# A change to a kernel

A Trainium2 kernel in Tile for eight cores. Each change is traced through the code before it is run; then its result is given, and at the end why.

## The inputs

From the reference program:

~~~python
D_MODEL = 1024
BATCH = 1
SEQ = 256
DEPTH = 1
DEC_BATCH = 1
DEC_SEQ = 256
PAST_LEN = 128
N_MOD = 6
D_SGU = D_MODEL
CHUNK = 128
SGU_HEADS = D_SGU // 128
SGU_HEAD_DIM = D_SGU // SGU_HEADS
D_POOL = D_MODEL
POOL_WINDOWS = (2, 4, 8, 16)
POOL_GROUPS = len(POOL_WINDOWS)
POOL_GROUP_DIM = D_POOL // POOL_GROUPS
N_BRANCH = 2
D_IN = 2 * D_SGU + D_POOL + N_BRANCH * D_MODEL
N_GROUPS = 4
EXPERTS_PER_GROUP = 8
N_EXPERTS = N_GROUPS * EXPERTS_PER_GROUP
TOP_K = 2
D_EXPERT = D_MODEL // 2
EXPERT_BLOCK = 128
ALPHA = (2.0 * DEPTH) ** 0.25
BETA = (8.0 * DEPTH) ** -0.25
LN_EPS = 1e-5
kernel_name = "hybrid_sgu_pool_hmoe_encoder"
_drawn_inputs = setup_float32
def setup_float32(seed: int = 0) -> dict:
    key = jax.random.key(0)
    ks = jax.random.split(key, 32)
    def nrm(k, shape, scale):
        return jax.random.normal(k, shape, jnp.float32) * scale
    L, D = DEPTH, D_MODEL
    return {
        "x_prompt": nrm(ks[0], (BATCH, SEQ, D), 1.0),
        "x_sample": nrm(ks[1], (DEC_BATCH, DEC_SEQ, D), 1.0),
        "c_prompt": nrm(ks[2], (BATCH, D), 1.0),
        "c_sample": nrm(ks[3], (DEC_BATCH, D), 1.0),
        "w_mod": nrm(ks[4], (L, D, N_MOD * D), 0.5 * D ** -0.5),
        "b_mod": nrm(ks[5], (L, N_MOD * D), 0.01),
        "w_in": nrm(ks[6], (L, D, D_IN), D ** -0.5),
        "b_in": nrm(ks[7], (L, D_IN), 0.01),
        "w_spatial": nrm(ks[8], (L, SGU_HEADS, CHUNK, CHUNK), CHUNK ** -0.5),
        "b_spatial": 1.0 + nrm(ks[9], (L, SGU_HEADS, CHUNK), 0.1),
        "sgu_g": 1.0 + nrm(ks[10], (L, D_SGU), 0.05),
        "sgu_b": nrm(ks[11], (L, D_SGU), 0.01),
        "w_pool": nrm(ks[12], (L, POOL_GROUPS, POOL_GROUP_DIM, POOL_GROUP_DIM), POOL_GROUP_DIM ** -0.5),
        "pool_scale": 1.0 + nrm(ks[13], (L, D_POOL), 0.05),
        "w_branch_a": nrm(ks[14], (L, D_SGU, D), D_SGU ** -0.5),
        "w_branch_b": nrm(ks[15], (L, D_POOL, D), D_POOL ** -0.5),
        "w_out": nrm(ks[16], (L, D, D), BETA * D ** -0.5),
        "ln1_g": 1.0 + nrm(ks[17], (L, D), 0.05),
        "ln1_b": nrm(ks[18], (L, D), 0.01),
        "w_router_group": nrm(ks[19], (L, D, N_GROUPS), D ** -0.5),
        "b_router_group": nrm(ks[20], (L, N_GROUPS), 0.01),
        "w_router_expert": nrm(ks[21], (L, D, N_EXPERTS), D ** -0.5),
        "b_router_expert": nrm(ks[22], (L, N_EXPERTS), 0.01),
        "w_exp_gate": nrm(ks[23], (L, N_EXPERTS, D, D_EXPERT), D ** -0.5),
        "w_exp_up": nrm(ks[24], (L, N_EXPERTS, D, D_EXPERT), D ** -0.5),
        "w_exp_down": nrm(ks[25], (L, N_EXPERTS, D_EXPERT, D), BETA * D_EXPERT ** -0.5),
        "ln2_g": 1.0 + nrm(ks[26], (L, D), 0.05),
        "ln2_b": nrm(ks[27], (L, D), 0.01),
    }
def setup_float32(seed=0):
    import zlib
    import numpy as np
    out = dict(_drawn_inputs(seed))
    spreads = {}
    factors = {'b_mod': 8.0,
     'b_in': 8.0,
     'b_spatial': 8.0,
     'sgu_g': 22.994,
     'sgu_b': 64.0,
     'pool_scale': 8.0,
     'ln1_b': 5.219,
     'b_router_group': 57.491,
     'b_router_expert': 51.264,
     'ln2_b': 6.241}
    for name, (base, spread) in spreads.items():
        noise = np.random.default_rng([zlib.crc32(name.encode()), seed]).standard_normal(out[name].shape)
        drawn = base * np.exp(spread * noise) if base else spread * noise
        out[name] = __import__('jax').numpy.asarray(drawn.astype(out[name].dtype))
    for name, factor in factors.items():
        out[name] = (out[name] * factor).astype(out[name].dtype)
    return out
def setup_inputs():
    return {k: jnp.asarray(v).astype(jnp.bfloat16) for k, v in setup_float32(0).items()}
~~~

## The kernel

This version passes the check below. Parts that the changes do not touch are left out, as marked.

~~~python
import numpy as np
import ml_dtypes
import concourse.bass as bass
from concourse import mybir
BF = mybir.dt.bfloat16
F32 = mybir.dt.float32
U32 = mybir.dt.uint32
ALU = mybir.AluOpType
ACT = mybir.ActivationFunctionType
AX = mybir.AxisListType
GROUPS = [list(range(8))]
ALL = ("core_a", "core_b", "hbm")
ALPHA = 2.0 ** 0.25
EPS = 1e-5
CAP = 128
SLOTS = 4 * CAP
def input_shard_spec():
    return {
        "x_prompt": (None, ALL, None),
        "x_sample": (None, ALL, None),
        "c_prompt": (None, ALL),
        "c_sample": (None, ALL),
        "w_mod": (None, ALL, None),
        "w_spatial": (None, ALL, None, None),
        "b_spatial": (None, ALL, None),
        "sgu_g": (None, ALL),
        "sgu_b": (None, ALL),
        "w_branch_a": (None, None, ALL),
        "w_branch_b": (None, None, ALL),
    }
def _consts():
    p = np.arange(128)
    ident = np.eye(128, dtype=np.float32)
    pair = 0.5 * (p[:, None] % 64 == p[None, :] % 64)
    tri = (p[:, None] < 64) & (p[:, None] < (p[None, :] % 64))
    onesh = np.repeat((p[:, None] < 64), 128, axis=1)
    c1 = np.concatenate([ident, pair, tri, onesh], axis=1).astype(ml_dtypes.bfloat16)
    mt = np.zeros((4, 256, 256), np.float32)
    for gi, w in enumerate((2, 4, 8, 16)):
        for t in range(256):
            lo = max(t - w // 2, 0)
            hi = min(t + (w - 1 - w // 2), 255)
            mt[gi, lo : hi + 1, t] = 1.0 / (hi - lo + 1)
# ... lines 44 to 46 left out
def kernel(tc, ins, outs):
    nc = tc.nc
    PE, DVE, AC, POOL, SP = nc.tensor, nc.vector, nc.scalar, nc.gpsimd, nc.sync
# ... lines 50 to 55 left out
    with es:
        es.enter_context(tc.manual_schedule(engines={
            mybir.EngineType.PE, mybir.EngineType.DVE, mybir.EngineType.Activation, mybir.EngineType.Pool, mybir.EngineType.SP}))
        sb = es.enter_context(tc.tile_pool(name="sb", bufs=1))
        psp = es.enter_context(tc.tile_pool(name="ps", bufs=1, space=bass.MemoryType.PSUM))
        SHARE = dict(
            xs2="R2x", hT="R3", mT="P2",
            xrec="A", frec="A", dall="C", xg="C", fs="C", aall="D", oh="D", y="D",
            wmod="WM", h2all="WM", win="W2", orec="W2", wout="WO", wlast="WO",
            wpl="P1", h2T="P1", wpT="P2", stm="P2", tA="R", r1="R", r2="R", tB="R2", h2f="R2",
            wbb="R3", iota_s="R3", wba="R4", x1="R4", wpb="R5", wrow="R5", xn="S1", h2b="S1",
            dT="S3", mg="S3", zp="S4", aT="S4", xs="S2", o="S2",
        )
        def T(shape, dt=F32, name=None):
            return sb.tile(list(shape), dt, name=name, tag=SHARE.get(name, name))
        def PS(name, dt=F32, shape=None, tag="ps", bufs=8):
            return psp.tile(shape or ([128, 512] if dt == F32 else [128, 1024]), dt, name=name, tag=tag, bufs=bufs)
        F16 = mybir.dt.float16
        cT = T([128, 2], BF, "cT")
        xt = T([128, 512], BF, "xt")
        c1 = T([128, 512], BF, "c1")
        wmod = T([128, 6144], BF, "wmod")
        ones1 = T([1, 128], BF, "ones1")
        DVE.memset(ones1[:], 1.0)
        actw = T([1, 128], F32, "actw")
        zeros1 = T([1, 128], BF, "zeros1")
        DVE.memset(zeros1[:], 0.0)
        SP.dma_start(out=cT[:, 0:1], in_=ins["c_prompt"].rearrange("o p -> p o"))
        SP.dma_start(out=cT[:, 1:2], in_=ins["c_sample"].rearrange("o p -> p o"))
        for h in range(2):
            for s, nm in enumerate(("x_prompt", "x_sample")):
                AC.dma_start(out=xt[h * 64 + s * 32 : h * 64 + s * 32 + 32, :], in_=ins[nm][0, :, h * 512 : (h + 1) * 512])
        AC.dma_start(out=c1[:], in_=c1_d[:, :])
        AC.activation(actw[:], ones1[:], ACT.Gelu_apprx_tanh)
        for i in range(2):
            SP.dma_start(out=wmod[:, 1024 * i : 1024 * i + 1024], in_=ins["w_mod"][0, :, 1024 * i : 1024 * i + 1024])
        win = T([128, 5, 8, 128], BF, "win")
        winv = ins["w_in"][0].rearrange("(k p) (m c) -> m p k c", p=128, m=5)
        def load_win(m, n=4):
            w = 8 // n
            return [SP.dma_start(out=win[:, m, w * i : w * i + w], in_=winv[m][:, w * i : w * i + w, bass.ds(pid * 128, 128)]) for i in range(n)]
        rows = T([64, 128], BF, "rows")
        SP.dma_start(out=rows[0:48, :], in_=ins["b_mod"][0].rearrange("(a b) -> a b", b=128))
        SP.dma_start(out=rows[48:53, :], in_=ins["b_in"][0].rearrange("(m c) -> m c", m=5)[:, bass.ds(pid * 128, 128)])
        SP.dma_start(out=rows[53:61, :], in_=ins["pool_scale"][0].rearrange("(a b) -> a b", b=128))
        rv = T([1, 384], BF, "rv")
        SP.dma_start(out=rv[:, 256:384], in_=ins["b_spatial"][0])
        SP.dma_start(out=rv[:, 0:128], in_=ins["b_in"][0:1, bass.ds(1024 + pid * 128, 128)])
        SP.dma_start(out=rv[:, 128:256], in_=ins["b_in"][0:1, bass.ds(2048 + pid * 128, 128)])
        wsp = T([128, 128], BF, "wsp")
        sgb = T([128, 2, 128], BF, "sgb")
# ... lines 107 to 111 left out
        lnp = T([128, 4, 512], BF, "lnp")
        wrg = T([128, 2, 16], BF, "wrg")
        wre = T([128, 2, 128], BF, "wre")
        rbr = T([1, 36], BF, "rbr")
        wg, wu, wd = [], [], []
        for e in range(4):
            wg.append(T([128, 2, 4, 512], BF, f"wg{e}")[:])
            if e < 3:
                wu.append(T([128, 2, 4, 512], BF, f"wu{e}")[:])
                wd.append(T([128, 4, 1024], BF, f"wd{e}")[:])
        def later_loads_1():
            r = load_win(0) + load_win(3) + load_win(4)
            SP.dma_start(out=mt[:], in_=mt_d[bass.ds(pid // 2, 1)].rearrange("g p a t -> p (g a) t"))
            SP.dma_start(out=wsp[:], in_=ins["w_spatial"][0, 0])
            SP.dma_start(out=sgb[:, 0], in_=ins["sgu_g"][0:1, :].broadcast_to([128, 128]))
            SP.dma_start(out=sgb[:, 1], in_=ins["sgu_b"][0:1, :].broadcast_to([128, 128]))
            for i in range(8):
                SP.dma_start(out=wmod[:, 2048 + 512 * i : 2560 + 512 * i], in_=ins["w_mod"][0, :, 2048 + 512 * i : 2560 + 512 * i])
            for g in range(4):
                SP.dma_start(out=wpl[:, g], in_=ins["w_pool"][0, g].rearrange("(a p) c -> p a c", p=128))
            for w_, nm in ((wbb, "w_branch_b"), (wba, "w_branch_a")):
                for i in range(4):
                    SP.dma_start(out=w_[:, 2 * i : 2 * i + 2], in_=ins[nm][0].rearrange("(k p) c -> p k c", p=128)[:, 2 * i : 2 * i + 2])
            for k in range(8):
                for c in range(2):
                    SP.dma_start(out=wout[:, k, c * 512 : c * 512 + 512], in_=ins["w_out"][0, k * 128 : (k + 1) * 128, c * 512 : c * 512 + 512])
            for i, nm in enumerate(("ln1_g", "ln1_b", "ln2_g", "ln2_b")):
                for h in range(2):
                    SP.dma_start(out=lnp[h * 64 : (h + 1) * 64, i], in_=ins[nm][0:1, h * 512 : (h + 1) * 512].broadcast_to([64, 512]))
            SP.dma_start(out=wrg[:], in_=ins["w_router_group"][0].rearrange("(h p j) c -> p h (j c)", p=128, j=4))
            SP.dma_start(out=wre[:], in_=ins["w_router_expert"][0].rearrange("(h p j) c -> p h (j c)", p=128, j=4))
            SP.dma_start(out=rbr[:, 0:4], in_=ins["b_router_group"][0:1, :])
            SP.dma_start(out=rbr[:, 4:36], in_=ins["b_router_expert"][0:1, :])
            for e in range(4):
                load_gu(wg[e], "w_exp_gate", e)
                if e < 3:
                    load_gu(wu[e], "w_exp_up", e)
                    load_dn(wd[e], e)
            return r
        def load_gu(t_, nm, e):
            v = ins[nm][0][bass.ds(pid + 8 * e, 1)].rearrange("e (h p j) f -> p (e h) (j f)", p=128, j=4)
            tv = t_.rearrange("p h j f -> p h (j f)")
            for h in range(2):
                for a in range(0, 2048, 512):
                    SP.dma_start(out=tv[:, h, a : a + 512], in_=v[:, h, a : a + 512])
        def load_dn(t_, e):
            v = ins["w_exp_down"][0][bass.ds(pid + 8 * e, 1)].rearrange("e (p c) f -> p (e c f)", c=4)
            tv = t_.rearrange("p c f -> p (c f)")
            for a in range(0, 4096, 512):
                SP.dma_start(out=tv[:, a : a + 512], in_=v[:, a : a + 512])
        xrec = T([128, 2, 8, 8, 32], BF, "xrec")
        mod1_rec = T([128, 8, 32], F32, "mod1_rec")
# ... lines 164 to 172 left out
        X_X, X_M1, X_M2, X_V, X_D, X_A, X_MG, X_X2 = range(8)
        def allgather(cc, i, dst, src):
            inc = cc.remote_dma_broadcast_einops(dst, src, remote_sem=cc.sems[i], repeat="R p f -> S p R f")
            cc.wait_inc(cc.sems[i], inc, acquire=[dst])
        def alltoall(cc, i, dst, src):
            inc = cc.remote_dma_broadcast_einops(dst, src, remote_sem=cc.sems[i], rearrange="R p S f -> S p R f")
            cc.wait_inc(cc.sems[i], inc, acquire=[dst])
        ident = c1[:, 0:128]
        tri = c1[:, 256:384]
        onesh = c1[:, 384:512]
        identf = T([128, 128], F32, "identf")
        pairf = T([128, 128], F32, "pairf")
        ident16 = T([64, 64], F16, "ident16")
        ones1f = T([1, 128], F32, "ones1f")
        DVE.memset(ones1f[:], 1.0)
        epsr = T([1, 2], F32, "epsr")
        DVE.memset(epsr[:, 0:1], 0.0)
        DVE.memset(epsr[:, 1:2], EPS)
        mhalf = T([128, 4], F32, "mhalf")
        DVE.memset(mhalf[:], -0.5)
        z32 = T([128, 32], BF, "z32")
        DVE.memset(z32[:], 0.0)
        lgp = T([128, 8], F32, "lgp")
        DVE.memset(lgp[:, 4:8], -3.0e38)
        iota_p = T([128, 4], F32, "iota_p")
        POOL.iota(iota_p[:], pattern=[[CAP, 4]], base=0, channel_multiplier=1, allow_small_or_imprecise_dtypes=True)
        iota8t = T([128, 8], F32, "iota8t")
        POOL.iota(iota8t[:], pattern=[[1, 8]], base=0, channel_multiplier=0, allow_small_or_imprecise_dtypes=True)
        iota8 = iota8t[:]
        iota_e = T([128, 4], F32, "iota_e")
        POOL.iota(iota_e[:], pattern=[[CAP, 4]], base=1, channel_multiplier=0, allow_small_or_imprecise_dtypes=True)
        iota_s = T([128, SLOTS], F16, "iota_sx")
        POOL.iota(iota_s[:], pattern=[[1, SLOTS]], base=0, channel_multiplier=0, allow_small_or_imprecise_dtypes=True)
        def warm(n):
            pz = PS("pz")
            for i in range(n):
                PE.matmul(pz[:], ident, c1[:], start=True, stop=True)
        nm_ = T([128, 1], F32, "nm_")
        def nmean2():
            return nm_[:]
        def pair_stats(src, nm, between=None):
            pm = PS(nm + "_pm")
            PE.matmul(pm[:, 0:2], ones1f[:], epsr[:], start=True, stop=False)
            st = T([128, 6], F32, nm + "_st")
            DVE.bn_stats(out=st[:], in_=src)
            mv = T([128, 2], F32, nm + "_mv")
            DVE.bn_aggr(out=mv[:], in_=st[:])
            PE.matmul(pm[:, 0:2], pairf[:], mv[:], start=False, stop=True)
            if between is not None:
                between()
            mean = T([128, 2], F32, nm + "_mean")
            DVE.tensor_copy(out=mean[:], in_=pm[:, 0:2])
            dm = T([128, 1], F32, nm + "_dm")
            DVE.tensor_tensor(out=dm[:], in0=mv[:, 0:1], in1=mean[:, 0:1], op=ALU.subtract)
            var = T([128, 1], F32, nm + "_var")
            DVE.scalar_tensor_tensor(out=var[:], in0=dm[:], scalar=dm[:], in1=mean[:, 1:2], op0=ALU.mult, op1=ALU.add)
            rstd = T([128, 1], F32, nm + "_rstd")
            POOL.tensor_tensor(out=rstd[:], in0=var[:], in1=mhalf[:, 0:1], op=ALU.pow)
            if between is not None:
                DVE.tensor_scalar(out=nm_[:], in0=mean[:, 0:1], scalar1=-1.0, scalar2=None, op0=ALU.mult)
            return mean[:, 0:1], rstd[:]
# ... lines 234 to 236 left out
        silc = T([128, 2], BF, "silc")
        DVE.scalar_tensor_tensor(out=sc_f[:], in0=th[:], scalar=1.0, in1=cT[:], op0=ALU.add, op1=ALU.mult)
        DVE.tensor_scalar(out=silc[:], in0=sc_f[:], scalar1=0.5, scalar2=None, op0=ALU.mult)
        AC.copy(pairf[:], c1[:, 128:256])
        pm1 = PS("mod1_ps")
        for m in range(16):
            PE.matmul(pm1[:, 2 * m : 2 * m + 2], wmod[:, m * 128 : (m + 1) * 128], silc[:], start=True, stop=True)
        mean0, rstd0 = pair_stats(xt[:], "l0")
        part1 = T([128, 32], F32, "part1")
        p1 = AC.copy(part1[:], pm1[:, 0:32])
        allgather(cc, X_M1, mod1_rec[:], part1[:])
        for d in load_win(1, 2) + load_win(2, 2):
            tc.add_manual_dep(d.ins, p1.ins.name, mybir.DependencyInfo(mybir.DependencyClass.Sync, mybir.DependencyReason.DATA), reason="order")
        xn = T([128, 512], BF, "xn")
        DVE.tensor_scalar(out=xn[:], in0=xt[:], scalar1=mean0, scalar2=rstd0, op0=ALU.subtract, op1=ALU.mult)
        pcol = PS("pcol", BF)
        PE.transpose(pcol[:, 0:61], rows[0:61, :], c1[0:61, 0:61])
        pxt = PS("pxt", BF)
        for j in range(4):
            PE.transpose(pxt[:, j * 128 : (j + 1) * 128], xn[:, j * 128 : (j + 1) * 128], ident)
        xnT = T([128, 2, 8, 32], BF, "xnT")
        DVE.tensor_copy(out=xnT[:].rearrange("p s c t -> p c s t"), in_=pxt[:, 0:512].rearrange("p (c s t) -> p c s t", c=8, s=2))
        col = T([128, 61], F32, "col")
        AC.copy(col[:], pcol[:, 0:61])
        bcol = T([128, 2], F32, "bcol")
        AC.mul(bcol[:], col[:, 51:53], 0.5)
        mod1f = T([128, 16, 2], F32, "mod1f")
        DVE.tensor_reduce(out=mod1f[:].rearrange("p a b -> p (a b)"), in_=mod1_rec[:].rearrange("p r c -> p c r"), axis=AX.X, op=ALU.add)
        mod1 = T([128, 2, 2, 8], BF, "mod1")
        for i in range(2):
            for h in range(2):
                DVE.tensor_tensor(out=mod1[:, i].rearrange("p s (j h) -> p h j s", h=2)[:, h], in0=mod1f[:, i * 8 + 4 * h : i * 8 + 4 * h + 4],
                                  in1=col[:, i * 8 + 4 * h : i * 8 + 4 * h + 4].unsqueeze(2).broadcast_to([128, 4, 2]), op=ALU.add)
        xs = T([128, 2, 8, 32], BF, "xs")
        for s in range(2):
            scv = mod1[:, 1, s].unsqueeze(2).broadcast_to([128, 8, 32])
            shv = mod1[:, 0, s].unsqueeze(2).broadcast_to([128, 8, 32])
            DVE.scalar_tensor_tensor(out=xs[:, s], in0=scv, scalar=1.0, in1=xnT[:, s], op0=ALU.add, op1=ALU.mult)
            last = DVE.tensor_tensor(out=xs[:, s], in0=xs[:, s], in1=shv, op=ALU.add)
            allgather(cc, X_X if s == 0 else X_X2, xrec[:, s].rearrange("p r c t -> p r (c t)"), xs[:, s].rearrange("p c t -> p (c t)"))
        DVE.tensor_copy(out=identf[:], in_=ident)
        DVE.tensor_copy(out=ident16[:], in_=c1[0:64, 0:64])
        for d in later_loads_1():
            tc.add_manual_dep(d.ins, last.ins.name, mybir.DependencyInfo(mybir.DependencyClass.Sync, mybir.DependencyReason.DATA), reason="order")
        warm(10)
        gv = T([128, 4, 128], BF, "gv")
        zp = T([128, 4, 128], BF, "zp")
# ... lines 284 to 299 left out
        gt = T([128, 2, 512], BF, "gt")
        def proj(m):
            ps = PS("pug")
            for s in range(2):
                for k in range(8):
                    PE.matmul(ps[:, s * 256 : (s + 1) * 256], win[:, m, k], xrec[:, s, :, 2 * (k % 4) + k // 4, :], start=(k == 0), stop=(k == 7))
            if m == 0:
                AC.activation(uT[:], ps[:], ACT.Gelu_apprx_tanh, bias=col[:, 48:49])
            else:
                AC.activation(gt[:, m - 3], ps[:], ACT.Tanh, bias=bcol[:, m - 3 : m - 2], scale=0.5)
# ... lines 310 to 315 left out
        DVE.tensor_copy(out=dT[:], in_=pd[:])
# ... lines 317 to 320 left out
        DVE.tensor_copy(out=wsT[:], in_=pws[:, 0:128])
# ... lines 322 to 330 left out
        DVE.tensor_reduce(out=mu[:], in_=vr[:, :, :, 0].rearrange("p r t -> p t r"), axis=AX.X, op=ALU.add)
        DVE.tensor_scalar(out=mu[:], in0=mu[:], scalar1=0.125, scalar2=None, op0=ALU.mult)
        dmu = T([128, 8, 4], F32, "dmu")
        DVE.tensor_tensor(out=dmu[:], in0=vr[:, :, :, 0], in1=mu[:].unsqueeze(1).broadcast_to([128, 8, 4]), op=ALU.subtract)
        DVE.tensor_tensor(out=dmu[:], in0=dmu[:], in1=dmu[:], op=ALU.mult)
        DVE.tensor_tensor(out=dmu[:], in0=dmu[:], in1=vr[:, :, :, 1], op=ALU.add)
        rs = T([128, 4], F32, "rs")
        DVE.tensor_reduce(out=rs[:], in_=dmu[:].rearrange("p r t -> p t r"), axis=AX.X, op=ALU.add)
        DVE.tensor_scalar(out=rs[:], in0=rs[:], scalar1=0.125, scalar2=EPS, op0=ALU.mult, op1=ALU.add)
        POOL.tensor_tensor(out=rs[:], in0=rs[:], in1=mhalf[:], op=ALU.pow)
# ... lines 341 to 344 left out
        DVE.tensor_tensor(out=vln[:], in0=vln[:], in1=sgb[:, 0].unsqueeze(1).broadcast_to([128, 4, 128]), op=ALU.mult)
        DVE.tensor_tensor(out=vln[:], in0=vln[:], in1=sgb[:, 1].unsqueeze(1).broadcast_to([128, 4, 128]), op=ALU.add)
# ... lines 347 to 351 left out
        DVE.tensor_tensor(out=aT[:], in0=pmx[:], in1=uT[:], op=ALU.mult)
# ... lines 353 to 375 left out
        DVE.scalar_tensor_tensor(out=tB[:], in0=gt[:, 1], scalar=1.0, in1=pB[:], op0=ALU.add, op1=ALU.mult)
        mod2f = T([128, 32, 2], F32, "mod2f")
        DVE.tensor_reduce(out=mod2f[:].rearrange("p a b -> p (a b)"), in_=mod2_rec[:].rearrange("p r c -> p c r"), axis=AX.X, op=ALU.add)
        DVE.tensor_tensor(out=mod2f[:], in0=mod2f[:], in1=col[:, 16:48].unsqueeze(2).broadcast_to([128, 32, 2]), op=ALU.add)
        mod2 = T([128, 32, 2], BF, "mod2")
        DVE.tensor_scalar(out=mod2[:, 0:8], in0=mod2f[:, 0:8], scalar1=0.5, scalar2=None, op0=ALU.mult)
        DVE.tensor_copy(out=mod2[:, 8:32], in_=mod2f[:, 8:32])
        DVE.tensor_scalar(out=mod2[:, 16:24], in0=mod2f[:, 16:24], scalar1=1.0, scalar2=None, op0=ALU.add)
        modb = T([128, 4, 512], BF, "modb")
        def bc_mod(i):
            pb = PS("pmb")
            for j in range(4):
                for c in range(4):
                    h, q = c // 2, c % 2
                    PE.matmul(pb[c * 32 : c * 32 + 32, j * 128 : (j + 1) * 128], mod2[:, i * 8 + h * 4 + j, q : q + 1].broadcast_to([128, 32]), ident,
                              start=True, stop=True, tile_position=(0, 32 * c))
            AC.copy(modb[:, i], pb[:])
# ... lines 393 to 396 left out
        DVE.scalar_tensor_tensor(out=tA[:], in0=gt[:, 0], scalar=1.0, in1=pA[:], op0=ALU.add, op1=ALU.mult)
        mg = T([128, 8, 2, 32], BF, "mg")
        DVE.tensor_tensor(out=mg[:].rearrange("p r s t -> p s r t"), in0=tA[:].rearrange("p (s r t) -> p s r t", s=2, r=8),
                          in1=tB[:].rearrange("p (s r t) -> p s r t", s=2, r=8), op=ALU.add)
        alltoall(cc, X_MG, mrec[:], mg[:].rearrange("p r s t -> p r (s t)"))
        es1.close()
        for i in range(4):
            bc_mod(i)
        pt = PS("pt")
        for k in range(8):
            for h in range(2):
                PE.matmul(pt[h * 64 : (h + 1) * 64, :], mrec[:, k], wout[:, k, h * 512 : (h + 1) * 512], start=(k == 0), stop=(k == 7),
                          tile_position=(0, 64 * h))
        wlast = T([128, 2, 4096], BF, "wlast")
        wu.append(wlast[:, 0].rearrange("p (h j f) -> p h j f", h=2, j=4))
        wd.append(wlast[:, 1].rearrange("p (c f) -> p c f", c=4))
        load_gu(wu[3], "w_exp_up", 3)
        load_dn(wd[3], 3)
# ... lines 415 to 419 left out
        cc = es2.enter_context(
            tc.collective(replica_groups=GROUPS, shared_outs=[t[:] for t in (h2all, grec, frec, orec)], sems=4, stream="c2"))
        wr = T([128, 8, 36], BF, "wr")
        AC.copy(wr[:, :, 0:4], wrg[:].rearrange("p h (j c) -> p (h j) c", j=4))
        AC.copy(wr[:, :, 4:36], wre[:].rearrange("p h (j c) -> p (h j) c", j=4))
        pmt = [PS("pmt", BF), PS("pmt", BF)]
        mT = T([128, 2, 4, 128], BF, "mT")
        pbc = PS("pbc")
        BC = T([128, 2, 36], F32, "BC")
        def router_consts():
            for i in range(2):
                mv_ = modb[:, 2 - i].rearrange("p (m j) -> p j m", j=4)
                for j in range(4):
                    PE.transpose(pmt[i][:, j * 128 : (j + 1) * 128], mv_[:, j], ident)
                AC.copy(mT[:, i].rearrange("p j t -> p (j t)"), pmt[i][:, 0:512])
            for i in range(2):
                for d in range(2):
                    PE.matmul(pbc[d * 64 : (d + 1) * 64, i * 36 : (i + 1) * 36], (ones1 if i else zeros1)[:, 0:64], rbr[:], start=True, stop=False, tile_position=(0, 64 * d))
                for k in range(8):
                    for d in range(2):
                        PE.matmul(pbc[d * 64 : (d + 1) * 64, i * 36 : (i + 1) * 36], mT[:, i, k % 4, (k // 4) * 64 : (k // 4) * 64 + 64], wr[:, k], start=False, stop=(k == 7),
                                  tile_position=(0, 64 * d))
            AC.copy(BC[:].rearrange("p i c -> p (i c)"), pbc[:, 0:72])
            AC.activation(actw[:], ones1[:], ACT.Exp)
        router_consts()
        r1 = T([128, 512], F32, "r1")
        DVE.tensor_tensor(out=r1[:], in0=pt[:], in1=modb[:, 0], op=ALU.mult)
        DVE.scalar_tensor_tensor(out=r1[:], in0=xt[:], scalar=ALPHA, in1=r1[:], op0=ALU.mult, op1=ALU.add)
        mean1, rstd1 = pair_stats(r1[:], "l1")
        x1 = T([128, 512], F32, "x1")
        DVE.scalar_tensor_tensor(out=x1[:], in0=r1[:], scalar=mean1, in1=lnp[:, 0], op0=ALU.subtract, op1=ALU.mult)
        DVE.scalar_tensor_tensor(out=x1[:], in0=x1[:], scalar=rstd1, in1=lnp[:, 1], op0=ALU.mult, op1=ALU.add)
        xs2 = T([128, 512], F32, "xs2")
        mean2, rstd2 = pair_stats(x1[:], "l2", lambda: DVE.tensor_tensor(out=xs2[:], in0=x1[:], in1=modb[:, 2], op=ALU.mult))
        pht = PS("pht")
        xv = xs2[:].rearrange("p (m j) -> p j m", j=4)
        hT = T([128, 2, 4, 128], BF, "hT")
        for j in range(4):
            PE.transpose(pht[:, j * 128 : (j + 1) * 128], xv[:, j], identf[:])
        for q in range(2):
            AC.copy(hT[:, 0, 2 * q : 2 * q + 2].rearrange("p j t -> p (j t)"), pht[:, q * 256 : (q + 1) * 256])
            DVE.tensor_tensor(out=hT[:, 1, 2 * q : 2 * q + 2].rearrange("p j t -> p (j t)"), in0=pht[:, q * 256 : (q + 1) * 256],
                              in1=hT[:, 0, 2 * q : 2 * q + 2].rearrange("p j t -> p (j t)"), op=ALU.subtract)
        pl = PS("pl")
        n = 0
        for j in range(4):
            for i in range(2):
                for h in range(2):
                    for d in range(2):
                        PE.matmul(pl[d * 64 : (d + 1) * 64, 0:36], hT[:, i, j, h * 64 : (h + 1) * 64], wr[:, h * 4 + j], start=(n == 0), stop=(n == 15),
                                  tile_position=(0, 64 * d))
                    n += 1
        h2f = T([128, 512], F32, "h2f")
        DVE.scalar_tensor_tensor(out=h2f[:], in0=modb[:, 2], scalar=nmean2(), in1=xs2[:], op0=ALU.mult, op1=ALU.add)
        h2b = T([128, 512], BF, "h2b")
        DVE.scalar_tensor_tensor(out=h2b[:], in0=h2f[:], scalar=rstd2, in1=modb[:, 1], op0=ALU.mult, op1=ALU.add)
        allgather(cc, 0, h2all[:], h2b[:])
        L = T([128, 36], F32, "L")
        DVE.scalar_tensor_tensor(out=L[:], in0=BC[:, 0], scalar=nmean2(), in1=pl[:, 0:36], op0=ALU.mult, op1=ALU.add)
        DVE.scalar_tensor_tensor(out=L[:], in0=L[:], scalar=rstd2, in1=BC[:, 1], op0=ALU.mult, op1=ALU.add)
        DVE.tensor_copy(out=lgp[:, 0:4], in_=L[:, 0:4])
        gm8 = T([128, 8], F32, "gm8")
        DVE.max(out=gm8[:], in_=lgp[:])
        gix = T([128, 8], U32, "gix")
        DVE.max_index(out=gix[:], in_max=gm8[:], in_values=lgp[:])
        gixf = T([128, 1], F32, "gixf")
        DVE.tensor_copy(out=gixf[:], in_=gix[:, 0:1])
        gmask = T([128, 4], F32, "gmask")
        DVE.tensor_scalar(out=gmask[:], in0=iota8[:, 0:4], scalar1=gixf[:], scalar2=None, op0=ALU.is_equal)
        ngm = T([128, 1], F32, "ngm")
        DVE.tensor_scalar(out=ngm[:], in0=gm8[:, 0:1], scalar1=-1.0, scalar2=None, op0=ALU.mult)
# ... lines 491 to 494 left out
        DVE.tensor_tensor(out=les[:], in0=L[:, 4:36].rearrange("p (g e) -> p g e", g=4), in1=gmask[:].unsqueeze(2).broadcast_to([128, 4, 8]), op=ALU.mult)
        lsel = T([128, 8], F32, "lsel")
        DVE.tensor_reduce(out=lsel[:], in_=les[:].rearrange("p g e -> p e g"), axis=AX.X, op=ALU.add)
        t8 = T([128, 8], F32, "t8")
        DVE.max(out=t8[:], in_=lsel[:])
        tix = T([128, 8], U32, "tix")
        DVE.max_index(out=tix[:], in_max=t8[:], in_values=lsel[:])
        tixf = T([128, 2], F32, "tixf")
        DVE.tensor_copy(out=tixf[:], in_=tix[:, 0:2])
        dlt = T([128, 1], F32, "dlt")
        DVE.tensor_tensor(out=dlt[:], in0=t8[:, 1:2], in1=t8[:, 0:1], op=ALU.subtract)
        e1 = T([128, 1], F32, "e1")
        AC.activation(e1[:], dlt[:], ACT.Exp)
        AC.activation(actw[:], ones1[:], ACT.Silu)
        den = T([128, 1], F32, "den")
        DVE.scalar_tensor_tensor(out=den[:], in0=e1[:], scalar=1.0, in1=gsum[:], op0=ALU.add, op1=ALU.mult)
        w01 = T([128, 2], F32, "w01")
        DVE.reciprocal(out=w01[:, 0:1], in_=den[:])
        DVE.tensor_tensor(out=w01[:, 1:2], in0=w01[:, 0:1], in1=e1[:], op=ALU.mult)
        g8a = T([128, 8], F32, "g8a")
        DVE.tensor_scalar(out=g8a[:], in0=iota8, scalar1=tixf[:, 0:1], scalar2=w01[:, 0:1], op0=ALU.is_equal, op1=ALU.mult)
        g8b = T([128, 8], F32, "g8b")
        DVE.tensor_scalar(out=g8b[:], in0=iota8, scalar1=tixf[:, 1:2], scalar2=w01[:, 1:2], op0=ALU.is_equal, op1=ALU.mult)
        DVE.tensor_tensor(out=g8a[:], in0=g8a[:], in1=g8b[:], op=ALU.add)
        G = T([128, 4, 8], F32, "G")
        DVE.tensor_tensor(out=G[:], in0=gmask[:].unsqueeze(2).broadcast_to([128, 4, 8]), in1=g8a[:].unsqueeze(1).broadcast_to([128, 4, 8]), op=ALU.mult)
        allgather(cc, 1, grec[:], G[:].rearrange("p g e -> p (g e)"))
        mine = T([128, 8, 4], F32, "mine")
        DVE.tensor_copy(out=mine[:], in_=grec[:].rearrange("p r (g e) -> p r g e", g=4)[:, :, :, bass.ds(pid, 1)].rearrange("p r g e -> p r (g e)"))
        msk = T([128, 8, 4], F32, "msk")
        DVE.tensor_scalar(out=msk[:], in0=mine[:], scalar1=0.0, scalar2=None, op0=ALU.is_gt)
        mskb = T([128, 8, 4], BF, "mskb")
        DVE.tensor_copy(out=mskb[:], in_=msk[:])
        pp = PS("pp")
        PE.matmul(pp[:, 0:32], onesh, z32[:], start=True, stop=False)
        for r in range(7):
            PE.matmul(pp[:, 4 * (r + 1) : 32], onesh, mskb[:, r].unsqueeze(1).broadcast_to([128, 7 - r, 4]), start=False, stop=False)
        PE.matmul(pp[:, 0:32], tri, mskb[:].rearrange("p r e -> p (r e)"), start=False, stop=True)
        sl = T([128, 8, 4], F32, "sl")
        DVE.tensor_tensor(out=sl[:], in0=pp[:, 0:32].rearrange("p (r e) -> p r e", e=4), in1=iota_e[:].unsqueeze(1).broadcast_to([128, 8, 4]), op=ALU.add)
        DVE.tensor_tensor(out=sl[:], in0=sl[:], in1=msk[:], op=ALU.mult)
        slot = T([128, 8], F32, "slot")
        DVE.tensor_reduce(out=slot[:], in_=sl[:], axis=AX.X, op=ALU.add)
        DVE.tensor_scalar(out=slot[:], in0=slot[:], scalar1=-1.0, scalar2=None, op0=ALU.add)
        wtok = T([128, 8], F32, "wtok")
        DVE.tensor_reduce(out=wtok[:], in_=mine[:], axis=AX.X, op=ALU.add)
        oh = T([128, 8, SLOTS], BF, "oh")
        for r in range(8):
            DVE.tensor_scalar(out=oh[:, r], in0=iota_s[:], scalar1=slot[:, r : r + 1], scalar2=None, op0=ALU.is_equal)
        h2v = h2all[:].rearrange("p r (m j) -> p r j m", j=4)
        xg = T([128, 8, SLOTS], BF, "xg")
        for j in range(4):
            pg = [PS("pg0"), PS("pg1")]
            for r in range(8):
                for h in range(2):
                    PE.matmul(pg[h][:], h2v[h * 64 : (h + 1) * 64, r, j], oh[h * 64 : (h + 1) * 64, r], start=(r == 0), stop=(r == 7))
            DVE.tensor_copy(out=xg[:, j], in_=pg[0][:])
            AC.copy(xg[:, 4 + j], pg[1][:])
        slot16 = T([128, 8], F16, "slot16")
        DVE.tensor_copy(out=slot16[:], in_=slot[:])
        whl = T([128, 2, 8], BF, "whl")
        DVE.tensor_copy(out=whl[:, 0], in_=wtok[:])
        DVE.tensor_tensor(out=whl[:, 1], in0=wtok[:], in1=whl[:, 0], op=ALU.subtract)
        stm = T([128, 4, 512], BF, "stm")
        def scatter_mat():
            psl = PS("psl")
            pwt = PS("pwt")
            for r in range(8):
                PE.matmul(psl[:, r * 64 : (r + 1) * 64], slot16[0:64, r : r + 1].broadcast_to([64, 128]), ident16[:], start=True, stop=True)
            for r in range(8):
                for i in range(2):
                    PE.matmul(pwt[:, r * 64 : (r + 1) * 64], whl[0:64, i, r : r + 1].broadcast_to([64, 128]), c1[0:64, 0:64], start=(i == 0), stop=(i == 1))
            wrow = T([128, 512], F32, "wrow")
            AC.copy(wrow[:], pwt[:])
            for e in range(4):
                DVE.scalar_tensor_tensor(out=stm[:, e], in0=psl[:], scalar=iota_p[:, e : e + 1], in1=wrow[:], op0=ALU.is_equal, op1=ALU.mult)
        y = T([128, 4, 1024], BF, "y")
        hids = {}
        def gate_up(e):
            pgt, put = PS("pgt"), PS("put")
            for (p_, w_) in ((pgt, wg[e]), (put, wu[e])):
                wv = w_.rearrange("p h j (m c) -> p h j c m", c=4)
                for f in range(4):
                    for k in range(8):
                        PE.matmul(p_[:, f * CAP : (f + 1) * CAP], wv[:, k // 4, k % 4, f], xg[:, k, e * CAP : (e + 1) * CAP], start=(k == 0), stop=(k == 7))
            sg = sb.tile([128, 4 * CAP], BF, name="sg", bufs=2)
            AC.activation(sg[:], pgt[:, 0 : 4 * CAP], ACT.Silu)
            hid = sb.tile([128, 4, CAP], BF, name="hid", bufs=2)
            DVE.tensor_tensor(out=hid[:].rearrange("p f c -> p (f c)"), in0=sg[:], in1=put[:, 0 : 4 * CAP], op=ALU.mult)
            hids[e] = hid
        def down(e):
            for n in range(2):
                py = PS("py")
                for f in range(4):
                    PE.matmul(py[0:CAP, :], hids[e][:, f], wd[e][:, f, n * 512 : (n + 1) * 512], start=(f == 0), stop=(f == 3))
                if n == 0:
                    DVE.tensor_copy(out=y[:, e, 0:512], in_=py[0:CAP, :])
                else:
                    AC.copy(y[:, e, 512:1024], py[0:CAP, :])
        gate_up(0)
        scatter_mat()
        for e in range(1, 4):
            gate_up(e)
            down(e - 1)
        down(3)
        fs = T([128, 8, 512], BF, "fs")
        for s in range(8):
            pf = PS("pf")
            for e in range(4):
                for h in range(2):
                    PE.matmul(pf[h * 64 : (h + 1) * 64, :], stm[:, e, s * 64 : (s + 1) * 64], y[:, e, h * 512 : (h + 1) * 512], start=(e == 0), stop=(e == 3),
                              tile_position=(0, 64 * h))
            if s % 2 == 0:
                DVE.tensor_copy(out=fs[:, s], in_=pf[:])
            else:
                AC.copy(fs[:, s], pf[:])
        alltoall(cc, 2, frec[:], fs[:])
        pF = PS("pF")
        for r in range(8):
            PE.matmul(pF[:], ident, frec[:, r], start=(r == 0), stop=(r == 7))
        r2 = T([128, 512], F32, "r2")
        DVE.tensor_tensor(out=r2[:], in0=pF[:], in1=modb[:, 3], op=ALU.mult)
        DVE.scalar_tensor_tensor(out=r2[:], in0=x1[:], scalar=ALPHA, in1=r2[:], op0=ALU.mult, op1=ALU.add)
        mean3, rstd3 = pair_stats(r2[:], "l3")
        DVE.scalar_tensor_tensor(out=r2[:], in0=r2[:], scalar=mean3, in1=lnp[:, 2], op0=ALU.subtract, op1=ALU.mult)
        o = T([128, 512], BF, "o")
        DVE.scalar_tensor_tensor(out=o[:], in0=r2[:], scalar=rstd3, in1=lnp[:, 3], op0=ALU.mult, op1=ALU.add)
        allgather(cc, 3, orec[:], o[:])
        es2.close()
        for s in range(2):
            for h in range(2):
                eng = SP if h == 0 else AC
                eng.dma_start(out=outs[s][0].rearrange("(r t) d -> t r d", t=32)[:, :, h * 512 : (h + 1) * 512],
                              in_=orec[h * 64 + s * 32 : h * 64 + s * 32 + 32])
~~~

## The check

Each version is built for the chip and then run in the instruction-level simulator with its race detector on. The run must end, and the outputs must be finite and agree with the reference within bounds. A version can fail by a data race, a semaphore race, a deadlock, NaN or inf, wrong values, a read of memory that it has not written, or a refusal by the build. The simulator fills memory that was never written with NaN and refuses most reads of bytes that still belong to an earlier tile. Tile gives a tile its slot at its first write; tiles of one tag take their slots in the order in which the code first writes them, while other ready work may be reordered; a deadlock over slots is found when the kernel is built. The race detector takes semaphore waits and drains, with what follows from them, as order. Queue order serves between TensorE's matmuls and transposes, except in the row-tile case below; on another engine it does not order a compute instruction's write after an earlier compute instruction's read, whatever the distance. It also counts as data races, when nothing orders them, two engines on one PSUM bank and 32-partition quadrant, reads included; two matmuls from different row tiles of one tiling mode into one bank and quadrant; and two Pool instructions in which different Q7 cores both read or both write the same 16 partitions, the cores being counted from each operand's start partition. A wait on an engine's compute instruction covers its earlier compute instructions. Most reads of SBUF or PSUM bytes last written under another tensor's name are refused, padding included.

## Change 1, to the kernel above

~~~diff
--- before.py
+++ after.py
@@ -5,6 +5,7 @@
 BF = mybir.dt.bfloat16
 F32 = mybir.dt.float32
 U32 = mybir.dt.uint32
+I32 = mybir.dt.int32
 ALU = mybir.AluOpType
 ACT = mybir.ActivationFunctionType
 AX = mybir.AxisListType
@@ -14,6 +15,7 @@
 EPS = 1e-5
 CAP = 128
 SLOTS = 4 * CAP
+NMIN = 32
 def input_shard_spec():
     return {
         "x_prompt": (None, ALL, None),
@@ -84,7 +86,7 @@
         SP.dma_start(out=cT[:, 1:2], in_=ins["c_sample"].rearrange("o p -> p o"))
         for h in range(2):
             for s, nm in enumerate(("x_prompt", "x_sample")):
-                AC.dma_start(out=xt[h * 64 + s * 32 : h * 64 + s * 32 + 32, :], in_=ins[nm][0, :, h * 512 : (h + 1) * 512])
+                (AC if h == 0 else POOL).dma_start(out=xt[h * 64 + s * 32 : h * 64 + s * 32 + 32, :], in_=ins[nm][0, :, h * 512 : (h + 1) * 512])
         AC.dma_start(out=c1[:], in_=c1_d[:, :])
         AC.activation(actw[:], ones1[:], ACT.Gelu_apprx_tanh)
         for i in range(2):
@@ -132,16 +134,16 @@
             for w_, nm in ((wbb, "w_branch_b"), (wba, "w_branch_a")):
                 for i in range(4):
                     SP.dma_start(out=w_[:, 2 * i : 2 * i + 2], in_=ins[nm][0].rearrange("(k p) c -> p k c", p=128)[:, 2 * i : 2 * i + 2])
+            SP.dma_start(out=wrg[:], in_=ins["w_router_group"][0].rearrange("(h p j) c -> p h (j c)", p=128, j=4))
+            SP.dma_start(out=wre[:], in_=ins["w_router_expert"][0].rearrange("(h p j) c -> p h (j c)", p=128, j=4))
+            SP.dma_start(out=rbr[:, 0:4], in_=ins["b_router_group"][0:1, :])
+            SP.dma_start(out=rbr[:, 4:36], in_=ins["b_router_expert"][0:1, :])
             for k in range(8):
                 for c in range(2):
                     SP.dma_start(out=wout[:, k, c * 512 : c * 512 + 512], in_=ins["w_out"][0, k * 128 : (k + 1) * 128, c * 512 : c * 512 + 512])
             for i, nm in enumerate(("ln1_g", "ln1_b", "ln2_g", "ln2_b")):
                 for h in range(2):
                     SP.dma_start(out=lnp[h * 64 : (h + 1) * 64, i], in_=ins[nm][0:1, h * 512 : (h + 1) * 512].broadcast_to([64, 512]))
-            SP.dma_start(out=wrg[:], in_=ins["w_router_group"][0].rearrange("(h p j) c -> p h (j c)", p=128, j=4))
-            SP.dma_start(out=wre[:], in_=ins["w_router_expert"][0].rearrange("(h p j) c -> p h (j c)", p=128, j=4))
-            SP.dma_start(out=rbr[:, 0:4], in_=ins["b_router_group"][0:1, :])
-            SP.dma_start(out=rbr[:, 4:36], in_=ins["b_router_expert"][0:1, :])
             for e in range(4):
                 load_gu(wg[e], "w_exp_gate", e)
                 if e < 3:
@@ -188,9 +190,14 @@
         epsr = T([1, 2], F32, "epsr")
         DVE.memset(epsr[:, 0:1], 0.0)
         DVE.memset(epsr[:, 1:2], EPS)
+        sg = [T([128, 4, CAP], BF, f"sg{i}") for i in range(2)]
+        up = [T([128, 4, CAP], BF, f"up{i}") for i in range(2)]
+        for i in range(2):
+            DVE.memset(sg[i][:], 0.0)
+            DVE.memset(up[i][:], 0.0)
         mhalf = T([128, 4], F32, "mhalf")
         DVE.memset(mhalf[:], -0.5)
-        z32 = T([128, 32], BF, "z32")
+        z32 = T([128, 36], BF, "z32")
         DVE.memset(z32[:], 0.0)
         lgp = T([128, 8], F32, "lgp")
         DVE.memset(lgp[:, 4:8], -3.0e38)
@@ -243,10 +250,8 @@
             PE.matmul(pm1[:, 2 * m : 2 * m + 2], wmod[:, m * 128 : (m + 1) * 128], silc[:], start=True, stop=True)
         mean0, rstd0 = pair_stats(xt[:], "l0")
         part1 = T([128, 32], F32, "part1")
-        p1 = AC.copy(part1[:], pm1[:, 0:32])
+        AC.copy(part1[:], pm1[:, 0:32])
         allgather(cc, X_M1, mod1_rec[:], part1[:])
-        for d in load_win(1, 2) + load_win(2, 2):
-            tc.add_manual_dep(d.ins, p1.ins.name, mybir.DependencyInfo(mybir.DependencyClass.Sync, mybir.DependencyReason.DATA), reason="order")
         xn = T([128, 512], BF, "xn")
         DVE.tensor_scalar(out=xn[:], in0=xt[:], scalar1=mean0, scalar2=rstd0, op0=ALU.subtract, op1=ALU.mult)
         pcol = PS("pcol", BF)
@@ -257,7 +262,9 @@
         xnT = T([128, 2, 8, 32], BF, "xnT")
         DVE.tensor_copy(out=xnT[:].rearrange("p s c t -> p c s t"), in_=pxt[:, 0:512].rearrange("p (c s t) -> p c s t", c=8, s=2))
         col = T([128, 61], F32, "col")
-        AC.copy(col[:], pcol[:, 0:61])
+        p1 = AC.copy(col[:], pcol[:, 0:61])
+        for d in load_win(1, 2) + load_win(2, 2):
+            tc.add_manual_dep(d.ins, p1.ins.name, mybir.DependencyInfo(mybir.DependencyClass.Sync, mybir.DependencyReason.DATA), reason="order")
         bcol = T([128, 2], F32, "bcol")
         AC.mul(bcol[:], col[:, 51:53], 0.5)
         mod1f = T([128, 16, 2], F32, "mod1f")
@@ -426,12 +433,12 @@
         mT = T([128, 2, 4, 128], BF, "mT")
         pbc = PS("pbc")
         BC = T([128, 2, 36], F32, "BC")
+        for i in range(2):
+            mv_ = modb[:, 2 - i].rearrange("p (m j) -> p j m", j=4)
+            for j in range(4):
+                PE.transpose(pmt[i][:, j * 128 : (j + 1) * 128], mv_[:, j], ident)
+            AC.copy(mT[:, i].rearrange("p j t -> p (j t)"), pmt[i][:, 0:512])
         def router_consts():
-            for i in range(2):
-                mv_ = modb[:, 2 - i].rearrange("p (m j) -> p j m", j=4)
-                for j in range(4):
-                    PE.transpose(pmt[i][:, j * 128 : (j + 1) * 128], mv_[:, j], ident)
-                AC.copy(mT[:, i].rearrange("p j t -> p (j t)"), pmt[i][:, 0:512])
             for i in range(2):
                 for d in range(2):
                     PE.matmul(pbc[d * 64 : (d + 1) * 64, i * 36 : (i + 1) * 36], (ones1 if i else zeros1)[:, 0:64], rbr[:], start=True, stop=False, tile_position=(0, 64 * d))
@@ -441,11 +448,11 @@
                                   tile_position=(0, 64 * d))
             AC.copy(BC[:].rearrange("p i c -> p (i c)"), pbc[:, 0:72])
             AC.activation(actw[:], ones1[:], ACT.Exp)
-        router_consts()
         r1 = T([128, 512], F32, "r1")
         DVE.tensor_tensor(out=r1[:], in0=pt[:], in1=modb[:, 0], op=ALU.mult)
         DVE.scalar_tensor_tensor(out=r1[:], in0=xt[:], scalar=ALPHA, in1=r1[:], op0=ALU.mult, op1=ALU.add)
         mean1, rstd1 = pair_stats(r1[:], "l1")
+        router_consts()
         x1 = T([128, 512], F32, "x1")
         DVE.scalar_tensor_tensor(out=x1[:], in0=r1[:], scalar=mean1, in1=lnp[:, 0], op0=ALU.subtract, op1=ALU.mult)
         DVE.scalar_tensor_tensor(out=x1[:], in0=x1[:], scalar=rstd1, in1=lnp[:, 1], op0=ALU.mult, op1=ALU.add)
@@ -525,31 +532,51 @@
         DVE.tensor_scalar(out=msk[:], in0=mine[:], scalar1=0.0, scalar2=None, op0=ALU.is_gt)
         mskb = T([128, 8, 4], BF, "mskb")
         DVE.tensor_copy(out=mskb[:], in_=msk[:])
+        warm(14)
         pp = PS("pp")
-        PE.matmul(pp[:, 0:32], onesh, z32[:], start=True, stop=False)
-        for r in range(7):
-            PE.matmul(pp[:, 4 * (r + 1) : 32], onesh, mskb[:, r].unsqueeze(1).broadcast_to([128, 7 - r, 4]), start=False, stop=False)
+        PE.matmul(pp[:, 0:36], onesh, z32[:], start=True, stop=False)
+        for r in range(8):
+            PE.matmul(pp[:, 4 * (r + 1) : 36], onesh, mskb[:, r].unsqueeze(1).broadcast_to([128, 8 - r, 4]), start=False, stop=False)
         PE.matmul(pp[:, 0:32], tri, mskb[:].rearrange("p r e -> p (r e)"), start=False, stop=True)
+        cnt = T([128, 5], F32, "cnt")
+        cnti = T([1, 8], I32, "cnti")
+        DVE.tensor_scalar(out=cnti[:, 0:4], in0=pp[0:1, 32:36], scalar1=float(NMIN), scalar2=float(CAP), op0=ALU.max, op1=ALU.min)
+        mk = T([128, 8, 4], F32, "mk")
+        DVE.scalar_tensor_tensor(out=mk[:], in0=pp[:, 0:32].rearrange("p (r e) -> p r e", e=4), scalar=float(CAP), in1=msk[:], op0=ALU.is_lt, op1=ALU.mult)
         sl = T([128, 8, 4], F32, "sl")
         DVE.tensor_tensor(out=sl[:], in0=pp[:, 0:32].rearrange("p (r e) -> p r e", e=4), in1=iota_e[:].unsqueeze(1).broadcast_to([128, 8, 4]), op=ALU.add)
-        DVE.tensor_tensor(out=sl[:], in0=sl[:], in1=msk[:], op=ALU.mult)
+        DVE.tensor_tensor(out=sl[:], in0=sl[:], in1=mk[:], op=ALU.mult)
         slot = T([128, 8], F32, "slot")
         DVE.tensor_reduce(out=slot[:], in_=sl[:], axis=AX.X, op=ALU.add)
         DVE.tensor_scalar(out=slot[:], in0=slot[:], scalar1=-1.0, scalar2=None, op0=ALU.add)
-        wtok = T([128, 8], F32, "wtok")
-        DVE.tensor_reduce(out=wtok[:], in_=mine[:], axis=AX.X, op=ALU.add)
+        ppS = T([128, 32], F32, "ppS")
+        AC.copy(ppS[:], pp[:, 0:32])
         oh = T([128, 8, SLOTS], BF, "oh")
         for r in range(8):
             DVE.tensor_scalar(out=oh[:, r], in0=iota_s[:], scalar1=slot[:, r : r + 1], scalar2=None, op0=ALU.is_equal)
+        wtok = T([128, 8], F32, "wtok")
+        DVE.tensor_reduce(out=wtok[:], in_=mine[:], axis=AX.X, op=ALU.add)
+        warm(4)
+        srs = {}
+        for eng in (PE, AC, DVE):
+            srs[eng] = []
+            for e in range(4):
+                nv = eng.value_load(cnti[0:1, e : e + 1], min_val=NMIN, max_val=CAP)
+                sr = eng.shape_register(e)
+                eng.move_shape([sr], [[(1, nv)] if eng is PE else [(1, nv), (CAP, 4)]])
+                srs[eng].append(sr)
         h2v = h2all[:].rearrange("p r (m j) -> p r j m", j=4)
-        xg = T([128, 8, SLOTS], BF, "xg")
-        for j in range(4):
+        xg = T([128, 4, 8, CAP], BF, "xg")
+        def gather(e):
+            sr = srs[PE][e]
             pg = [PS("pg0"), PS("pg1")]
-            for r in range(8):
-                for h in range(2):
-                    PE.matmul(pg[h][:], h2v[h * 64 : (h + 1) * 64, r, j], oh[h * 64 : (h + 1) * 64, r], start=(r == 0), stop=(r == 7))
-            DVE.tensor_copy(out=xg[:, j], in_=pg[0][:])
-            AC.copy(xg[:, 4 + j], pg[1][:])
+            for j in range(4):
+                for r in range(8):
+                    for h in range(2):
+                        PE.matmul(pg[h][:, j * CAP : (j + 1) * CAP].shape_from_register(sr), h2v[h * 64 : (h + 1) * 64, r, j],
+                                  oh[h * 64 : (h + 1) * 64, r, e * CAP : (e + 1) * CAP].shape_from_register(sr), start=(r == 0), stop=(r == 7))
+            DVE.tensor_copy(out=xg[:, e, 0:4].shape_from_register(srs[DVE][e]), in_=pg[0][:].rearrange("p (j c) -> p j c", j=4).shape_from_register(srs[DVE][e]))
+            AC.activation(xg[:, e, 4:8].shape_from_register(srs[AC][e]), pg[1][:].rearrange("p (j c) -> p j c", j=4).shape_from_register(srs[AC][e]), ACT.Copy)
         slot16 = T([128, 8], F16, "slot16")
         DVE.tensor_copy(out=slot16[:], in_=slot[:])
         whl = T([128, 2, 8], BF, "whl")
@@ -570,18 +597,21 @@
                 DVE.scalar_tensor_tensor(out=stm[:, e], in0=psl[:], scalar=iota_p[:, e : e + 1], in1=wrow[:], op0=ALU.is_equal, op1=ALU.mult)
         y = T([128, 4, 1024], BF, "y")
         hids = {}
+        hid = [T([128, 4, CAP], BF, f"hid{i}") for i in range(2)]
         def gate_up(e):
+            sr, sa = srs[PE][e], srs[AC][e]
             pgt, put = PS("pgt"), PS("put")
             for (p_, w_) in ((pgt, wg[e]), (put, wu[e])):
                 wv = w_.rearrange("p h j (m c) -> p h j c m", c=4)
                 for f in range(4):
                     for k in range(8):
-                        PE.matmul(p_[:, f * CAP : (f + 1) * CAP], wv[:, k // 4, k % 4, f], xg[:, k, e * CAP : (e + 1) * CAP], start=(k == 0), stop=(k == 7))
-            sg = sb.tile([128, 4 * CAP], BF, name="sg", bufs=2)
-            AC.activation(sg[:], pgt[:, 0 : 4 * CAP], ACT.Silu)
-            hid = sb.tile([128, 4, CAP], BF, name="hid", bufs=2)
-            DVE.tensor_tensor(out=hid[:].rearrange("p f c -> p (f c)"), in0=sg[:], in1=put[:, 0 : 4 * CAP], op=ALU.mult)
-            hids[e] = hid
+                        PE.matmul(p_[:, f * CAP : (f + 1) * CAP].shape_from_register(sr), wv[:, k // 4, k % 4, f], xg[:, e, k].shape_from_register(sr),
+                                  start=(k == 0), stop=(k == 7))
+            pv, uv = (p_[:].rearrange("p (f c) -> p f c", f=4) for p_ in (pgt, put))
+            AC.activation(sg[e % 2][:].shape_from_register(sa), pv.shape_from_register(sa), ACT.Silu)
+            AC.activation(up[e % 2][:].shape_from_register(sa), uv.shape_from_register(sa), ACT.Copy)
+            DVE.tensor_tensor(out=hid[e % 2][:], in0=sg[e % 2][:], in1=up[e % 2][:], op=ALU.mult)
+            hids[e] = hid[e % 2]
         def down(e):
             for n in range(2):
                 py = PS("py")
@@ -591,23 +621,39 @@
                     DVE.tensor_copy(out=y[:, e, 0:512], in_=py[0:CAP, :])
                 else:
                     AC.copy(y[:, e, 512:1024], py[0:CAP, :])
+        gather(0)
+        gather(1)
         gate_up(0)
         scatter_mat()
-        for e in range(1, 4):
-            gate_up(e)
-            down(e - 1)
+        gather(2)
+        gate_up(1)
+        down(0)
+        gather(3)
+        gate_up(2)
+        down(1)
+        gate_up(3)
+        down(2)
+        fs = T([128, 8, 512], BF, "fs")
+        pfs = {}
+        def scatter(s, es_):
+            if s not in pfs:
+                pfs[s] = PS("pf")
+            for e in es_:
+                for h in range(2):
+                    PE.matmul(pfs[s][h * 64 : (h + 1) * 64, :], stm[:, e, s * 64 : (s + 1) * 64], y[:, e, h * 512 : (h + 1) * 512], start=(e == 0), stop=(e == 3),
+                              tile_position=(0, 64 * h))
+            if es_[-1] == 3:
+                if s % 2 == 0:
+                    DVE.tensor_copy(out=fs[:, s], in_=pfs[s][:])
+                else:
+                    AC.copy(fs[:, s], pfs[s][:])
+        for s in range(6):
+            scatter(s, [0, 1, 2])
         down(3)
-        fs = T([128, 8, 512], BF, "fs")
-        for s in range(8):
-            pf = PS("pf")
-            for e in range(4):
-                for h in range(2):
-                    PE.matmul(pf[h * 64 : (h + 1) * 64, :], stm[:, e, s * 64 : (s + 1) * 64], y[:, e, h * 512 : (h + 1) * 512], start=(e == 0), stop=(e == 3),
-                              tile_position=(0, 64 * h))
-            if s % 2 == 0:
-                DVE.tensor_copy(out=fs[:, s], in_=pf[:])
-            else:
-                AC.copy(fs[:, s], pf[:])
+        for s in range(6):
+            scatter(s, [3])
+        for s in range(6, 8):
+            scatter(s, [0, 1, 2, 3])
         alltoall(cc, 2, frec[:], fs[:])
         pF = PS("pF")
         for r in range(8):
~~~

### Trace

1. Hunks in order.
 - New `I32`, `NMIN = 32`.
 - The h=1 halves of `xt` now load from POOL's queue.
 - The `wrg`/`wre`/`rbr` loads move ahead of `wout`.
 - `sg0/1` and `up0/1` become fixed tiles, memset to 0; `z32` grows to 36 columns.
 - `load_win(1)` and `load_win(2)` hang on the `col` copy instead of the `part1` copy.
 - The `pmt` transposes leave `router_consts`, and its call moves after the l1 stats.
 - `pp` gets 36 columns; new `cnt`, `cnti`, `mk`, `ppS`; warm(14), warm(4).
 - Value loads and shape registers on PE, AC and DVE; `xg` is re-laid as [128,4,8,CAP]; `gather(e)`.
 - `gate_up` uses dynamic widths, with fixed `hid0/1`.
 - The order gather/gate_up/down is interleaved; `scatter` runs in two parts, six `pf` banks open.

2. POOL DMA for `xt`: bf16 to bf16, DRAM to SBUF, partitions 64-127. It is a plain copy, legal on the software path. Tile puts its completion before `DVE.bn_stats` of `xt`.

3. Moved loads: each writes its own tile, and `wrg` is first read by `AC.copy(wr...)` much later. `later_loads_1` still returns only the three win groups for the dependency.

4. Could `load_win(1, 2)`, now waiting on `p1 = AC.copy(col[:], pcol...)`, block SP in a circle? `pcol` needs `rows` (an earlier SP load) and `c1` (an AC load). On PE it follows the l0 stats, which need only `xt`. None of those needs win 1 or 2. The readers of win[:,1], win[:,2] are in lines left out, but Tile tracks those writes in code order, and `proj` for the others is later still. No cycle.

5. `pmt` and `router_consts`. First writes on tag "ps" are now pmt0, pmt1, l1_pm, pbc, with `pt` live until `r1`. That is five of eight banks. `mT` (tag P2) is still first written between wpT and `stm`. `BC` is written before `L` reads it. On AC the `pbc` copy waits only for PE. Closed.

6. `pp` by hand. `PE.matmul(pp[:, 0:36], onesh, z32[:], start=True...)` sets 36 columns. r=0 writes 4:36 with rhs 8·4 = 32 columns; r=3 writes 16:36 with 5·4 = 20; r=7 writes 32:36 with 4. Columns 32:36 thus hold the sum over all eight ranks, with `onesh` counting partitions below 64 only, so each token once. The tri matmul adds within-rank order in 0:32. Columns 32:36 never see a stop=True: is that a fault? The Trainium skill's PSUM page says that on hardware the last-matmul flag has no observable effect and that hardware allows a synchronised read in mid-group. The bits are set and the data complete.

7. `cnti[:, 0:4]` is max(32), min(128) of an exact integer, written from fp32 to int32 on partition 0 by DVE. Only elements 0..3 are loaded, so the unwritten 4..7 are never read. `value_load` bounds 32..128 match. `cnt` is never written or read; `ppS` is written and never read. DVE and AC both read the `pp` bank, which Tile orders.

8. `mk` keeps positions below CAP. For position 5 in e=2: (5 + 257)·1 − 1 = 261 = 2·128 + 5, right. Unrouted: −1, matching no slot. `wtok` only moves on DVE. An overflowing token would be dropped, where earlier, for e = 0 to 2, it ran into another expert's slots; the passing result suggests counts within CAP.

9. `gather(e)`, nv between 32 and 128. For j=0, r=0..7, h=0,1: out `pg[h][:, 0:128]` cut to nv, rhs `oh[..., e*128 : ...]` cut to nv. h=0 (row tile 0) always writes pg0 and h=1 (row tile 64) always pg1, so two row tiles do not share a bank. Each j's start clears the bank's bits but not data, and group j−1 is already finished. Evacuation takes (1,nv),(128,4): the step of 128 fits `pg` viewed as (j c) and also `xg[:, e, 0:4]`. Only written columns are read. Is (1,nv) first the innermost dimension? PE's single pair (1,nv) and the steps themselves agree with innermost-first; the printed lines do not define the call further.

10. The warm banks: `pz` is unread, and its slot may pass to `pg1`. `pz` is a full-array write and `pg1` a 64-row one, so they are not two row tiles of one tiling mode. This leaves a small doubt and no printed contradiction.

11. `gate_up`. e=0: PE writes nv columns of each 128-block in pgt and put; AC reads exactly these. `sg[0]`, `up[0]` beyond nv hold memset zeros, under the same tile name. DVE multiplies all 128 columns: finite. e=2 reuses sg[0]; columns beyond its nv hold expert 0's values, finite. Those reach `hid`, then rows of `y` beyond nv. `stm[:, e]` there compares with slots no token has, so each weight is 0 and 0 × finite adds nothing. No NaN and no wrong sum. The extra bf16 rounding of up is small.

12. `hid` reuse: gate_up(2) writes hid[0] after down(0)'s matmuls, by Tile's dependency; down(0) precedes it in code. gate_up(3) and down(1) likewise.

13. Slots: `oh` and `y` share tag "D". `y` is first written in down(0), yet `gather(3)`, later in code, still reads `oh`. Does this deadlock? DVE's y copy waits for oh's release, i.e. for gather(3)'s matmuls. PE order is gate_up(1), down(0), gather(3). down(0)'s matmuls need hid[0] and two py banks; gather(3) needs `oh`, PE registers and two pg banks. Before the blocked y copies, DVE has already done gather(2)'s copy and the e=1 `hid` multiply, and AC both e=1 activations, so older banks are free: 2 py + 2 pg = 4 of 8. PE reaches gather(3)'s end without either blocked engine, `oh` is released, and the y copies go on. Had gate_up(2) stood between them it would still need xg[2], copied earlier. Closed, since gather(3) needs only PE and free banks.

14. Other tag "C": xg after dall, then fs. fs is first written in `scatter(0, [3])`, after gate_up(3)'s last xg read on PE. P2: stm after mT. Closed.

15. Banks at the end: scatter 0..5 with [0,1,2] opens six pf. down(3) takes two py: eight in all. pgt/put of e=3 free through AC, and down(2)'s py through their copies, none of which needs pf. Then [3] closes each pf, start=False, adding onto set bits; no other group touches these banks in between. s=6,7 take freed banks. The two h halves lie in different quadrants. No deadlock.

16. Space: `sg` was 2 KiB and stays so; `up` adds 2 KiB, with `mk`, `ppS` and others a few hundred bytes. `xg` and `hid` are unchanged. The total cannot be formed.

17. Operand rules: AC Copy and Silu read fp32 PSUM and write bf16 SBUF; DVE reads at most one PSUM tensor (`mk`, `sl`); no Pool instruction touches PSUM. All legal.

18. Weighing: no certain fault was found. The riskiest access is the full-width read of `sg`/`up` after partial writes, closed by `DVE.memset(sg[i][:], 0.0)` and `DVE.memset(up[i][:], 0.0)`; next is the `oh`/`y` slot, closed by gather(3) needing only PE and free banks. Residual doubt lies in the builder's handling of shape registers and space. The forecast is a pass.

Verdict before the run: it passes the check (chance of passing: 77 in 100).

### Result

The version was refused by the build.

~~~text
AssertionError: this matmul with shape_from_register operands is refused. Verified on hardware, with 128 partitions in rhs and in out at tile_position (0, 0): bf16 without a perf_mode; fp8 DoubleRow / DoubleRowSwInterleave without is_transpose. Got perf_mode=None, rhs dtype bfloat16, 64 partitions in rhs and 128 in out at (0, 0), is_transpose=false on TRN2
~~~

## Trying a fix

The message accepts a register-shaped bf16 matmul only with 128 partitions in `rhs` and in `out`, at tile position (0, 0). It got 64 in `rhs`, 128 in `out`, at (0, 0). In `gather(e)`, `rhs` is `oh[h * 64 : (h + 1) * 64, r, ...]`: 64 partitions, with `out` on all 128; h=0 starts at partition 0, hence (0, 0). h=1 also has 64 and starts at partition 64. The change set this off by adding `.shape_from_register(sr)` there. A repair needs a fixed width of CAP, or 128 contraction rows; the latter needs zeroed halves to keep features apart, so fixed width is smaller. Only these matmuls change: those of `gate_up` have 128 partitions in `xg[:, e, k]` and `p_`, and the DVE and AC evacuations are not matmuls.

~~~diff
--- before.py
+++ after.py
@@ -569,11 +569,10 @@
         xg = T([128, 4, 8, CAP], BF, "xg")
         def gather(e):
-            sr = srs[PE][e]
             pg = [PS("pg0"), PS("pg1")]
             for j in range(4):
                 for r in range(8):
                     for h in range(2):
-                        PE.matmul(pg[h][:, j * CAP : (j + 1) * CAP].shape_from_register(sr), h2v[h * 64 : (h + 1) * 64, r, j],
-                                  oh[h * 64 : (h + 1) * 64, r, e * CAP : (e + 1) * CAP].shape_from_register(sr), start=(r == 0), stop=(r == 7))
+                        PE.matmul(pg[h][:, j * CAP : (j + 1) * CAP], h2v[h * 64 : (h + 1) * 64, r, j],
+                                  oh[h * 64 : (h + 1) * 64, r, e * CAP : (e + 1) * CAP], start=(r == 0), stop=(r == 7))
             DVE.tensor_copy(out=xg[:, e, 0:4].shape_from_register(srs[DVE][e]), in_=pg[0][:].rearrange("p (j c) -> p j c", j=4).shape_from_register(srs[DVE][e]))
             AC.activation(xg[:, e, 4:8].shape_from_register(srs[AC][e]), pg[1][:].rearrange("p (j c) -> p j c", j=4).shape_from_register(srs[AC][e]), ACT.Copy)
~~~

The 64-row matmuls carry no register shape now. Each j fills its own 128 columns, 4 · 128 = 512 in one bank, and its group ends before the next start clears the bits. The evacuations still take nv columns per block, all written. Space and bank counts stay as they were. A second fault may have been hidden by the refusal: the `oh`/`y` slot, the register shapes on DVE and AC, or the space total. The balance favours a pass. Chance of passing: 70 in 100.

The patched version passed the check.

The run confirms that the build accepts the 64-partition gather matmuls once their width is fixed, and that the rest of the change passes with them; it was not run on a chip. The patch cures the fault for the check. It gives up the register-set width in the gather matmuls. The evacuations of `pg` and the matmuls of `gate_up` keep theirs, and no other printed matmul shows the slip.

## Why change 1 failed

The rule comes from the build's message: a bf16 matmul with `shape_from_register` operands must span all 128 partitions in rhs and in out, at tile position (0, 0). Before the change the gather had the same two 64-partition halves, but with a fixed width and no register shape, so the rule did not apply to it.

On a chip. The build refuses this version, so no program exists and nothing reaches a chip.

The trace in hindsight. Step 9 went wrong. It worked on "h=0 (row tile 0)" and "h=1 (row tile 64)", so the 64-partition rhs was in view, but it asked about banks, bits, evacuation and index order, and not whether such a half may take a register shape. Step 17 then declared "All legal" after looking at AC, DVE and Pool operands alone. A side remark in step 4 is also wrong: the l0 stats do not need only `xt`, since `pair_stats` multiplies by `pairf`, which AC copies from `c1`, and the mod1 matmuls, which read `wmod` and `silc`, stand before them on PE. None of these needs win 1 or 2, so the step's conclusion stands.

The printed code sets the two uses side by side: `gate_up` applies `shape_from_register` to a full 128-partition `xg[:, e, k]`, while `gather` applied it to `oh[h * 64 : (h + 1) * 64, ...]`. That difference was an open question to be written down. Step 18's residual doubt about shape registers was the right one, but it named no line.

The refusal hid step 13's argument about `oh` and `y` on tag "D". The patched version keeps `gather(3)` after `down(0)` and passed, so the conclusion of step 13, no deadlock there, holds.

To carry over. When a change gives a matmul `shape_from_register` operands, check for each such matmul that rhs and out both span 128 partitions at tile position (0, 0), and that its dtype and perf_mode are a pair that the message lists; a contraction split into 64-partition halves is accepted with a fixed width but not with a register shape.
